# A change to a kernel

A Trainium2 kernel in Tile. Each change is traced through the code before it is run; then its result is given, and at the end why.

## The inputs

From the reference program:

~~~python
D_MODEL = 1024
BATCH = 1
SEQ = 512
DEPTH = 1
CHUNK = 64
Q_BLOCK = 128
A_HEADS = 8
A_HEAD_DIM = 64
A_WIDTH = A_HEADS * A_HEAD_DIM
B_HEADS = 8
B_Q_RANK = 256
B_KV_RANK = 128
B_NOPE = 64
B_ROPE = 32
B_V_DIM = 64
B_WIDTH = B_HEADS * B_V_DIM
ROPE_BASE = 10000.0
FFN_HIDDEN = 2816
NORM_EPS = 1e-6
NEG_INF = -1e30
IN_SIZES = (A_WIDTH, A_WIDTH, A_WIDTH, A_HEADS, B_Q_RANK, B_KV_RANK, B_ROPE, D_MODEL, D_MODEL)
IN_WIDTH = 3 * A_WIDTH + A_HEADS + B_Q_RANK + B_KV_RANK + B_ROPE + 2 * D_MODEL
kernel_name = "hybrid_fox_mla_gated_block"
_drawn_inputs = setup_inputs
def setup_inputs(seed: int = 0) -> dict:
    key = jax.random.key(seed)
    ks = jax.random.split(key, 20)
    f32 = jnp.float32
    def w(k, shape, fan_in):
        return jax.random.normal(k, shape, f32) * (fan_in ** -0.5)
    def gain(k, shape):
        return 1.0 + 0.05 * jax.random.normal(k, shape, f32)
    x = jax.random.normal(ks[0], (BATCH, SEQ, D_MODEL), f32)
    offsets = jax.random.randint(ks[1], (BATCH, 1), 0, 100000, dtype=jnp.int32)
    positions = offsets + jnp.arange(SEQ, dtype=jnp.int32)[None, :]
    return {
        "x": x,
        "positions": positions,
        "norm_mix_g": gain(ks[2], (DEPTH, D_MODEL)),
        "w_in": w(ks[3], (DEPTH, D_MODEL, IN_WIDTH), D_MODEL),
        "b_forget": jax.random.uniform(ks[4], (DEPTH, A_HEADS), f32, 1.0, 5.0),
        "q_a_norm_g": gain(ks[5], (DEPTH, B_Q_RANK)),
        "w_q_up": w(ks[6], (DEPTH, B_Q_RANK, B_HEADS * (B_NOPE + B_ROPE)), B_Q_RANK),
        "kv_a_norm_g": gain(ks[7], (DEPTH, B_KV_RANK)),
        "w_kv_up": w(ks[8], (DEPTH, B_KV_RANK, B_HEADS * (B_NOPE + B_V_DIM)), B_KV_RANK),
        "w_branch_a": w(ks[9], (DEPTH, A_WIDTH, D_MODEL), A_WIDTH),
        "w_branch_b": w(ks[10], (DEPTH, B_WIDTH, D_MODEL), B_WIDTH),
        "b_gate": 0.02 * jax.random.normal(ks[11], (DEPTH, 2 * D_MODEL), f32),
        "w_out": w(ks[12], (DEPTH, D_MODEL, D_MODEL), D_MODEL),
        "norm_ffn_g": gain(ks[13], (DEPTH, D_MODEL)),
        "w_ffn_gate": w(ks[14], (DEPTH, D_MODEL, FFN_HIDDEN), D_MODEL),
        "w_ffn_up": w(ks[15], (DEPTH, D_MODEL, FFN_HIDDEN), D_MODEL),
        "w_ffn_down": w(ks[16], (DEPTH, FFN_HIDDEN, D_MODEL), FFN_HIDDEN),
        "norm_final_g": gain(ks[17], (D_MODEL,)),
    }
def setup_inputs(seed=0):
    import zlib
    import numpy as np
    out = dict(_drawn_inputs(seed))
    spreads = {}
    factors = {'norm_mix_g': 3.092,
     'q_a_norm_g': 8.0,
     'kv_a_norm_g': 8.0,
     'b_gate': 8.0,
     'norm_ffn_g': 6.667}
    for name, (base, spread) in spreads.items():
        noise = np.random.default_rng([zlib.crc32(name.encode()), seed]).standard_normal(out[name].shape)
        drawn = base * np.exp(spread * noise) if base else spread * noise
        out[name] = __import__('jax').numpy.asarray(drawn.astype(out[name].dtype))
    for name, factor in factors.items():
        out[name] = (out[name] * factor).astype(out[name].dtype)
    return out
~~~

## The kernel

This version passes the check below. Parts that the changes do not touch are left out, as marked.

~~~python
import math
from contextlib import ExitStack
import concourse.bass as bass
import concourse.tile as tile
from concourse import mybir
from concourse._compat import with_exitstack
F32 = mybir.dt.float32
F32R = mybir.dt.float32r
BF16 = mybir.dt.bfloat16
I32 = mybir.dt.int32
AF = mybir.ActivationFunctionType
ALU = mybir.AluOpType
AX = mybir.AxisListType
P = 128
D = 1024
S = 512
NT = S // P
KC = D // P
NH = 8
CHUNK = 64
HID = 2816
NHC = HID // P
EPS = 1e-6
NEG = -1e30
ROPE = 32
HALF = ROPE // 2
QR = 256
KVR = 128
NFA = 8
MISC0 = 3 * 512
MISCW = NFA + QR + KVR + ROPE
GATE0 = MISC0 + MISCW
SCALE_A = 64 ** -0.5
SCALE_B = 96 ** -0.5
RINT = 12582912.0
PTS = S - P
PTW = 3 * PTS + S
C_ID, C_MASK, C_INVF = 0, 128, 256
C1W = C_INVF + HALF
def _turn_constants():
    out = []
    for unit in (2.0 ** 21, 2.0 ** 11, 2.0):
        f = _frac_turn(unit)
        a = round(f * 8192.0) / 8192.0
        out.append((unit, a, f - a))
    return out
def _frac_turn(unit):
    from fractions import Fraction
    pi = Fraction(314159265358979323846264338327950288419716939937510, 10 ** 50)
    t = Fraction(int(unit)) / (2 * pi)
    return float(t - round(t))
@with_exitstack
def tile_hybrid_fox_mla_block(
    ctx: ExitStack,
    tc: tile.TileContext,
    x, xT, positions, norm_mix_gT, w_in, b_forget, q_a_norm_g, w_q_up, kv_a_norm_g, w_kv_up,
    w_branch_a, w_branch_b, b_gate, w_out, norm_ffn_g, w_ffn_gate, w_ffn_up, w_ffn_down,
    norm_final_g, cst, cst_tri, cst_rows, out,
):
    nc = tc.nc
    ctx.enter_context(nc.allow_non_contiguous_dma(reason="weight strips and broadcasts"))
    x2 = x.rearrange("b s d -> (b s) d")
    out2 = out.rearrange("b s d -> (b s) d")
    w_in, w_q_up, w_kv_up = w_in[0], w_q_up[0], w_kv_up[0]
    w_branch_a, w_branch_b, w_out = w_branch_a[0], w_branch_b[0], w_out[0]
    w_ffn_gate, w_ffn_up, w_ffn_down = w_ffn_gate[0], w_ffn_up[0], w_ffn_down[0]
    big = ctx.enter_context(tc.tile_pool(name="big", bufs=1))
    ps = ctx.enter_context(tc.tile_pool(name="ps", bufs=1, space=bass.MemoryType.PSUM))
    def u8(shape, dtype, name):
        return big.tile(shape, dtype, name=name, tag="u8", bufs=17)
    def small(shape, name, dtype=F32, bufs=2):
        return big.tile(shape, dtype, name=name, tag=name, bufs=bufs)
    def tmp(shape, name, dtype=F32):
        return big.tile(shape, dtype, name=name, tag="p", bufs=4)
    def bank(tag, name):
        return ps.tile([P, 512], F32, name=name, tag=tag, bufs=3 if tag == "a" else 5)
    def split(hi, lo, src, scale=None):
        if scale is None:
            one = nc.scalar.copy(out=hi, in_=src)
            two = nc.vector.tensor_tensor(out=lo, in0=src, in1=hi.bitcast(F32), op=ALU.subtract)
        else:
            one = nc.scalar.activation(out=hi, in_=src, func=AF.Copy, scale=scale)
            two = nc.vector.scalar_tensor_tensor(out=lo, in0=src, scalar=scale, in1=hi.bitcast(F32),
                                                 op0=ALU.mult, op1=ALU.subtract)
        if pin[1]:
            tc.keep_in_program_order(one)
            tc.keep_in_program_order(two)
    pin = [False, False]
    def matmul(*args, **kw):
        ins = nc.tensor.matmul(*args, **kw)
        if pin[0]:
            tc.keep_in_program_order(ins)
    def transpose128(*args):
        ins = nc.tensor.transpose(*args)
        if pin[0]:
            tc.keep_in_program_order(ins)
    def mm3(o, a, b, start, stop):
        matmul(o, lhsT=a[0], rhs=b[0], start=start, stop=False)
        matmul(o, lhsT=a[0], rhs=b[1], start=False, stop=False)
        matmul(o, lhsT=a[1], rhs=b[0], start=False, stop=stop)
    def weights(src, a, b, spare=False):
        raw = big.tile([P, a, b], F32, name="wraw", tag="wr", bufs=2)
        nc.sync.dma_start(out=raw, in_=src)
        return split_weights(raw, spare)
    def split_weights(raw, spare=False):
        a, b = raw.shape[1:]
        hi = big.tile([P, a, b], F32R, name="whi", tag="pt" if spare else "wh", bufs=4 if spare else 3)
        lo = big.tile([P, a, b], F32R, name="wlo", tag="pt" if spare else "wl", bufs=4 if spare else 3)
        split(hi, lo, raw)
        return hi, lo
    def keep(ins):
        if pin[1]:
            tc.keep_in_program_order(ins)
    def rsqrt(m, n, name, out=None):
        q = small([P, n], name + "_q")
        keep(nc.scalar.activation(out=q, in_=m, func=AF.Ln, scale=-1.0))
        keep(nc.scalar.activation(out=q, in_=q, func=AF.Exp, scale=-0.5))
        t = small([P, n], name + "_t")
        if n == 1:
            keep(nc.vector.scalar_tensor_tensor(out=t, in0=q, scalar=m, in1=q, op0=ALU.mult, op1=ALU.mult))
        else:
            keep(nc.vector.tensor_tensor(out=t, in0=m, in1=q, op=ALU.mult))
            keep(nc.vector.tensor_tensor(out=t, in0=t, in1=q, op=ALU.mult))
        r = small([P, n], name + "_r") if out is None else out
        keep(nc.vector.scalar_tensor_tensor(out=r, in0=t, scalar=3.0, in1=q, op0=ALU.add, op1=ALU.mult))
        return r
    def mean4(out, ss, width):
        keep(nc.vector.tensor_scalar(out=out, in0=ss, scalar1=-4.0 / width, scalar2=-4.0 * EPS, op0=ALU.mult, op1=ALU.add))
    def mean_rsqrt(parts, width, name, out=None):
        m = small([P, 1], name + "_m")
        mean4(m, parts[0], width)
        for p_ in parts[1:]:
            keep(nc.vector.scalar_tensor_tensor(out=m, in0=p_, scalar=-4.0 / width, in1=m, op0=ALU.mult, op1=ALU.add))
        return rsqrt(m, 1, name, out)
# ... lines 135 to 137 left out
    mraw = [big.tile([P, 2, MISCW], F32, name="wraw", tag="wr", bufs=2)]
    nc.scalar.dma_start(out=mraw[0][:, 0, :], in_=w_in[0:P, MISC0:GATE0])
    posr = small([P, NT], "posr", I32, bufs=1)
    nc.gpsimd.dma_start(out=posr, in_=positions.rearrange("b (t p) -> p (b t)", p=P))
    rot = big.tile([P, 26, NT * HALF], F32, name="rot", tag="pt", bufs=4)
    def rv(i):
        return rot[:, i, :]
    invf = rv(20)[:, 0:HALF]
    nc.gpsimd.dma_start(out=invf, in_=cst[:, C_INVF:])
    c1 = big.tile([P, C_INVF], F32, name="c1", tag="c1", bufs=1)
    nc.gpsimd.dma_start(out=c1, in_=cst[:, 0:C_INVF])
    stage = big.tile([P, PTW], F32, name="stage", tag="pt", bufs=4)
    tri, krow = stage[:, 0:S], stage[:, S:2 * S]
    bgr = stage[0:16, 1152:1280]
    yfa = u8([P, 4, S], F32, "yfa")
    qrt = yfa[:, 0:2, :].rearrange("p a b -> p (a b)")
    qrow = yfa[96:100, 2, :]
    rbc = [yfa[:, 3, :]]
    krs = big.tile([P, S], F32R, name="krs", tag="krs", bufs=1)
    gm = u8([P, 512], F32, "gm")
    xr = [u8([P, 2, D], F32, f"xr{i}") for i in range(2)]
    sq = xr[1].rearrange("p t (h n) -> p (t h) n", h=2)
    xf = [u8([P, 4, S], F32, f"xf{i}") for i in range(2)]
    def load_xf(k):
        nc.sync.dma_start(out=xf[k // 4][:, k % 4, :], in_=xT[k * P:(k + 1) * P, :])
    def load_rows(t):
        nc.sync.dma_start(out=xr[t // 2][:, t % 2, :], in_=x2[t * P:(t + 1) * P, :])
    mh = [u8([P, 4, MISCW], F32R, f"mhi{c}") for c in range(2)]
    ml = [u8([P, 4, MISCW], F32R, f"mlo{c}") for c in range(2)]
    def load_misc(c):
        if c == 0:
            nc.sync.dma_start(out=mraw[0][:, 1, :], in_=w_in[P:2 * P, MISC0:GATE0])
            return
        raw = big.tile([P, 2, MISCW], F32, name="wraw", tag="wr" if c < 2 else "pt", bufs=2 if c < 2 else 4)
        nc.sync.dma_start(out=raw, in_=w_in[c * 256:(c + 1) * 256, MISC0:GATE0].rearrange("(k p) n -> p k n", p=P))
        mraw.append(raw)
    graw = {}
    gw = {}
    early = [8, 9, 10, 11]
    def gate_columns(m):
        return w_in[:, GATE0 + m * P:GATE0 + (m + 1) * P].rearrange("(k p) n -> p k n", p=P)
    def load_gate(n):
        graw[n] = big.tile([P, KC, P], F32, name="wraw", tag="wr" if n < 2 else "pt", bufs=2 if n < 2 else 4)
        nc.sync.dma_start(out=graw[n], in_=gate_columns(early[n]))
    def split_gate(n):
        gw[early[n]] = split_weights(graw[n])
    def split_misc(c):
        k = 2 * (c % 2)
        split(mh[c // 2][:, k:k + 2, :], ml[c // 2][:, k:k + 2, :], mraw[c])
    zb = big.tile([P, 512], BF16, name="zb", tag="p", bufs=4)
    nc.vector.memset(zb, 0.0)
    for _ in range(12):
        matmul(bank("a", "warm"), lhsT=zb[:, 0:P], rhs=zb, start=True, stop=True)
    for ld in "f0 m0 f1 f2 m1 f3 f4 m2 f5 f6 m3 f7 w0 r0 r1 w1 r2 r3 w2".split():
        {"f": load_xf, "m": load_misc, "w": load_gate, "r": load_rows}[ld[0]](int(ld[1]))
    nc.sync.dma_start(out=gm[:, 0:QR], in_=q_a_norm_g.broadcast_to([P, QR]))
    nc.sync.dma_start(out=gm[:, QR:QR + KVR], in_=kv_a_norm_g.broadcast_to([P, KVR]))
    nc.sync.dma_start(out=gm[:, 384:384 + NFA], in_=b_forget.broadcast_to([P, NFA]))
    ident = c1[:, C_ID:C_ID + P]
    zf = rv(16)[:, 0:NT * NFA].rearrange("p (t h) -> p t h", t=NT)
    krr = rot[:, 17:19, :].rearrange("p a b -> p (a b)").rearrange("p (t f) -> p t f", t=NT)
    xTh = [u8([P, 4, S], F32R, f"xTh{i}") for i in range(2)]
    xTl = [u8([P, 4, S], F32R, f"xTl{i}") for i in range(2)]
    def xt(k, cols=slice(None)):
        return xTh[k // 4][:, k % 4, cols], xTl[k // 4][:, k % 4, cols]
    def to_features(rows, hi, lo, t, tag):
        for c in range(2):
            pt = bank(tag, "ptr")
            for j in range(4):
                transpose128(pt[:, j * P:(j + 1) * P], rows[:, (4 * c + j) * P:(4 * c + j + 1) * P], ident)
            cols = slice(t * P, (t + 1) * P)
            split(hi[c][:, :, cols], lo[c][:, :, cols], pt.rearrange("p (j n) -> p j n", j=4))
    sin = rv(19).rearrange("p (t f) -> p t f", t=NT)
    cos = rv(9).rearrange("p (t f) -> p t f", t=NT)
    def rotary_angles():
        tt, ts = nc.gpsimd.tensor_tensor, nc.gpsimd.tensor_scalar
        def stt(out, in0, scalar, in1, op0, op1):
            ts(out=mid, in0=in0, scalar1=scalar, scalar2=None, op0=op0)
            tt(out=out, in0=mid, in1=in1, op=op1)
        mid = rv(8)
        post = small([P, NT], "post", bufs=1)
        nc.gpsimd.tensor_copy(out=post, in_=posr)
        ang, dig, q0, acc, fr = rv(0), rv(1), rv(2), rv(3), rv(4)
        tt(
            out=ang.rearrange("p (t f) -> p t f", t=NT),
            in0=post.unsqueeze(2).broadcast_to([P, NT, HALF]),
            in1=invf.unsqueeze(1).broadcast_to([P, NT, HALF]), op=ALU.mult)
        for n, (unit, fa, fb) in enumerate(_turn_constants()):
            ts(out=dig, in0=ang, scalar1=1.0 / unit, scalar2=RINT, op0=ALU.mult, op1=ALU.add)
            ts(out=dig, in0=dig, scalar1=-RINT, scalar2=None, op0=ALU.add)
            stt(out=ang, in0=dig, scalar=-unit, in1=ang, op0=ALU.mult, op1=ALU.add)
            ts(out=q0, in0=dig, scalar1=fa, scalar2=RINT, op0=ALU.mult, op1=ALU.add)
            ts(out=q0, in0=q0, scalar1=-RINT, scalar2=None, op0=ALU.add)
            stt(out=fr, in0=dig, scalar=fa, in1=q0, op0=ALU.mult, op1=ALU.subtract)
            stt(out=fr, in0=dig, scalar=fb, in1=fr, op0=ALU.mult, op1=ALU.add)
            if n == 0:
                nc.gpsimd.tensor_copy(out=acc, in_=fr)
            else:
                tt(out=acc, in0=acc, in1=fr, op=ALU.add)
        stt(out=acc, in0=ang, scalar=1.0 / (2 * math.pi), in1=acc, op0=ALU.mult, op1=ALU.add)
        ts(out=q0, in0=acc, scalar1=RINT, scalar2=None, op0=ALU.add)
        ts(out=q0, in0=q0, scalar1=-RINT, scalar2=None, op0=ALU.add)
        tt(out=acc, in0=acc, in1=q0, op=ALU.subtract)
        t2, sh, ch = rv(5), rv(6), rv(7)
        tt(out=t2, in0=acc, in1=acc, op=ALU.mult)
        sc = [(-1) ** i * math.pi ** (2 * i + 1) / math.factorial(2 * i + 1) for i in range(7)]
        cc = [(-1) ** i * math.pi ** (2 * i) / math.factorial(2 * i) for i in range(8)]
        for dst, co in ((sh, sc), (ch, cc)):
            ts(out=dst, in0=t2, scalar1=co[-1], scalar2=None, op0=ALU.mult)
            for a in co[-2:0:-1]:
                stt(out=dst, in0=dst, scalar=a, in1=t2, op0=ALU.add, op1=ALU.mult)
            ts(out=dst, in0=dst, scalar1=co[0], scalar2=None, op0=ALU.add)
        tt(out=sh, in0=sh, in1=acc, op=ALU.mult)
        flat = "p t f -> p (t f)"
        stt(out=sin.rearrange(flat), in0=sh, scalar=2.0, in1=ch, op0=ALU.mult, op1=ALU.mult)
        tt(out=q0, in0=sh, in1=sh, op=ALU.mult)
        ts(out=cos.rearrange(flat), in0=q0, scalar1=-2.0, scalar2=1.0, op0=ALU.mult, op1=ALU.add)
    rotary_angles()
    nc.gpsimd.dma_start(out=bgr, in_=b_gate.rearrange("o (m p) -> (o m) p", p=P))
    nc.gpsimd.dma_start(out=tri, in_=cst_tri)
    nc.gpsimd.dma_start(out=krow[96:100, :], in_=cst_rows[:, S:])
    nc.gpsimd.dma_start(out=qrow, in_=cst_rows[:, 0:S])
    rcol = small([P, NT], "rcol", bufs=1)
    shift = small([P, 112], "shift", bufs=1)
    nc.gpsimd.memset(shift[:, 0:2], 0.0)
    pin[1] = True
    ssx = small([P, NT], "ssx", bufs=1)
    for st in "f0 k0 f1 k1 f2 m1 f3 f4 m2 f5 f6 m3 f7 t0 t1 t2 t3 r0 w0 w1".split():
        n = int(st[1])
        if st[0] == "k":
            split(mh[0][:, n, :], ml[0][:, n, :], mraw[0][:, n, :])
        elif st[0] == "m":
            split_misc(n)
        elif st[0] == "w":
            split_gate(n)
        elif st[0] == "f":
            split(xTh[n // 4][:, n % 4, :], xTl[n // 4][:, n % 4, :], xf[n // 4][:, n % 4, :], scale=gcol[:, n:n + 1])
        elif st[0] == "r":
            m = small([P, NT], "nx_m", bufs=1)
            mean4(m, ssx, D)
            rsqrt(m, NT, "nx", out=rcol)
        else:
            row = xr[n // 2][:, n % 2, :]
            tc.keep_in_program_order(nc.scalar.activation(out=row, in_=row, func=AF.Square, accum_out=ssx[:, n:n + 1]))
    pin[1] = False
    cq = u8([P, 2, 2, S], F32R, "cq")
    kvs = u8([P, 4, S], F32R, "kvs")
    pms = [bank("b", f"pm{t}") for t in range(NT)]
    def token_rms_rows():
        pr = bank("a", "prb")
        for t in range(NT):
            transpose128(pr[:, t * P:(t + 1) * P], rcol[:, t:t + 1].broadcast_to([P, P]), ident)
        nc.scalar.copy(out=rbc[0], in_=pr)
    jobs = [(t, k, p_) for k in range(6) for t in range(NT) for p_ in range(3)]
    jobs += [(t, k, p_) for t in range(NT) for k in range(6, KC) for p_ in range(3)]
    pin[0] = True
    for n, (t, k, p_) in enumerate(jobs):
        if n == 84:
            token_rms_rows()
        matmul(pms[t][:, :MISCW], lhsT=xt(k, slice(t * P, (t + 1) * P))[p_ == 2],
               rhs=(mh, ml)[p_ == 1][k // 4][:, k % 4, :], start=(k, p_) == (0, 0), stop=(k, p_) == (KC - 1, 2))
    qraw = u8([P, 2, NH * 96], F32, "qraw")
    qraw = [qraw[:, k, :] for k in range(2)]
    kvraw = big.tile([P, D], F32, name="wraw", tag="pt", bufs=4)
    for k in range(2):
        nc.sync.dma_start(out=qraw[k], in_=w_q_up[k * P:(k + 1) * P, :])
    nc.sync.dma_start(out=kvraw, in_=w_kv_up)
    def value_tiles(name):
        vt = [u8([P, 2, NH, P], F32R, f"{name}{i}") for i in range(2)]
        return [vt[t // 2][:, t % 2, :, :] for t in range(NT)]
    def put_values(v, pv, scale=None):
        src = pv.rearrange("p (h d) -> p h d", d=64)
        split(v[:, :, 0:64], v[:, :, 64:128], src, scale)
    va = []
    def project_va(n):
        if n == 0:
            va.extend(value_tiles("va"))
        w = [weights(w_in[c * 512:(c + 1) * 512, 1024 + n * 256:1280 + n * 256].rearrange("(k p) n -> p k n", p=P), 4, 256)
             for c in range(2)]
        for t in range(NT):
            pv = bank("a", "pva")
            for k in range(KC):
                mm3(pv[:, 0:256], xt(k, slice(t * P, (t + 1) * P)), (w[k // 4][0][:, k % 4, :], w[k // 4][1][:, k % 4, :]),
                    k == 0, k == KC - 1)
                yield
            put_values(va[t][:, 4 * n:4 * n + 4, :], pv[:, 0:256], rcol[:, t:t + 1])
    pp = bank("b", "pp")
    transpose128(pp[:, 0:16], bgr, ident[0:16, 0:16])
    nbg = small([P, 16], "nbg", bufs=1)
    nc.vector.tensor_scalar(out=nbg, in0=pp[:, 0:16], scalar1=-1.0, scalar2=None, op0=ALU.mult)
    gate = {}
    def gates(m):
        if m % 4 == 0:
            gate[m // 4] = u8([P, 4, S], F32, f"gate{m // 4}")
        w = gw[m] if m in gw else weights(gate_columns(m), KC, P)
        pg = bank("a", "pg")
        for k in range(KC):
            mm3(pg, (w[0][:, k, :], w[1][:, k, :]), xt(k), k == 0, k == KC - 1)
            yield
        g = gate[m // 4][:, m % 4, :]
        nc.vector.tensor_tensor(out=g, in0=pg, in1=rbc[0], op=ALU.mult)
        nc.scalar.activation(out=g, in_=g, func=AF.Exp, scale=-1.0, bias=nbg[:, m:m + 1])
        nc.gpsimd.tensor_scalar(out=g, in0=g, scalar1=1e30, scalar2=None, op0=ALU.min)
        nc.scalar.activation(out=g, in_=g, func=AF.Ln, bias=1.0)
        nc.scalar.activation(out=g, in_=g, func=AF.Exp, scale=-1.0)
    def narrow(t0, n):
        ss = small([P, 2, n], "mss")
        m = small([P, 2, n], "mm")
        for t in range(t0, t0 + n):
            jk = sq[:, 1 + t % 3, :]
            rt = rcol[:, t:t + 1]
            for j, c0, c1_ in ((0, 8, 264), (1, 264, 392)):
                keep(nc.scalar.activation(out=jk[:, c0 - 8:c1_ - 8], in_=pms[t][:, c0:c1_], func=AF.Square, scale=rt,
                                     accum_out=ss[:, j, t - t0:t - t0 + 1]))
        mean4(m[:, 0, :], ss[:, 0, :], QR)
        mean4(m[:, 1, :], ss[:, 1, :], KVR)
        q = rsqrt(m.rearrange("p j t -> p (j t)"), 2 * n, "mr").rearrange("p (j t) -> p j t", j=2)
        rr = small([P, 2, n], "rr")
        keep(nc.vector.tensor_tensor(out=rr, in0=q, in1=rcol[:, t0:t0 + n].unsqueeze(1).broadcast_to([P, 2, n]), op=ALU.mult))
        for t in range(t0, t0 + n):
            pm = pms[t]
            rt = rcol[:, t:t + 1]
            cn = cns[t] = tmp([P, QR + KVR], "cn")
            keep(nc.vector.scalar_tensor_tensor(out=cn[:, :QR], in0=pm[:, 8:264], scalar=rr[:, 0, t - t0:t - t0 + 1],
                                           in1=gm[:, 0:QR], op0=ALU.mult, op1=ALU.mult))
            keep(nc.vector.scalar_tensor_tensor(out=cn[:, QR:], in0=pm[:, 264:392], scalar=rr[:, 1, t - t0:t - t0 + 1],
                                           in1=gm[:, QR:QR + KVR], op0=ALU.mult, op1=ALU.mult))
            keep(nc.vector.tensor_scalar(out=krr[:, t, :], in0=pm[:, 392:424], scalar1=rt, scalar2=None, op0=ALU.mult))
            keep(nc.vector.scalar_tensor_tensor(out=zf[:, t, :], in0=pm[:, 0:8], scalar=rt, in1=gm[:, 384:384 + NFA],
                                           op0=ALU.mult, op1=ALU.add))
    cns = {}
    def narrow_to_features(t):
        cols = slice(t * P, (t + 1) * P)
        pt = bank("b", "ptc")
        for j in range(3):
            transpose128(pt[:, j * P:(j + 1) * P], cns[t][:, j * P:(j + 1) * P], ident)
        split(cq[:, 0, :, cols], cq[:, 1, :, cols], pt[:, :256].rearrange("p (j n) -> p j n", j=2))
        split(kvs[:, 0, cols], kvs[:, 1, cols], pt[:, 256:384])
    pre = (None for m in early for _ in gates(m))
    stages = iter([11, 0, 4, 0, 3, 0, 1, 1, 2, 0, 0, 1, 4])
    def step():
        for _ in range(next(stages, 0)):
            next(pre, None)
    kr3 = rot[:, 10:16, :].rearrange("p a b -> p (a b)").rearrange("p (t j f) -> p t j f", t=NT, j=3)
    def rotary_key():
        ra, rb = rv(8).rearrange("p (t f) -> p t f", t=NT), rv(5).rearrange("p (t f) -> p t f", t=NT)
        k1, k2 = krr[:, :, 0:HALF], krr[:, :, HALF:ROPE]
        nc.gpsimd.tensor_tensor(out=ra, in0=k1, in1=cos, op=ALU.mult)
        nc.gpsimd.tensor_tensor(out=rb, in0=k2, in1=sin, op=ALU.mult)
        nc.gpsimd.tensor_tensor(out=kr3[:, :, 0, 0:HALF], in0=ra, in1=rb, op=ALU.subtract)
        nc.gpsimd.tensor_tensor(out=ra, in0=k2, in1=cos, op=ALU.mult)
        nc.gpsimd.tensor_tensor(out=rb, in0=k1, in1=sin, op=ALU.mult)
        nc.gpsimd.tensor_tensor(out=kr3[:, :, 0, HALF:ROPE], in0=ra, in1=rb, op=ALU.add)
        for j in (1, 2):
            nc.gpsimd.tensor_copy(out=kr3[:, :, j, :], in_=kr3[:, :, 0, :])
    qn = u8([P, 2, 2, 512], F32R, "qn")
    upw = u8([P, 4, 512], F32R, "upw")
    qrw = [upw[:, c, :].rearrange("p (k n) -> p k n", k=2) for c in range(2)]
    vw = [upw[:, 2, :], upw[:, 3, :]]
    heads8 = "p (h e) -> p h e"
    def split_up():
        for k in range(2):
            src = qraw[k].rearrange(heads8, h=NH)
            split(qn[:, 0, k, :].rearrange(heads8, h=NH), qn[:, 1, k, :].rearrange(heads8, h=NH), src[:, :, 0:64])
            split(qrw[0][:, k, :].rearrange(heads8, h=NH), qrw[1][:, k, :].rearrange(heads8, h=NH), src[:, :, 64:96])
        src = kvraw.rearrange(heads8, h=NH)
        split(kvs[:, 2, :].rearrange(heads8, h=NH), kvs[:, 3, :].rearrange(heads8, h=NH), src[:, :, 0:64])
        split(vw[0].rearrange(heads8, h=NH), vw[1].rearrange(heads8, h=NH), src[:, :, 64:128])
    pin[1] = True
    narrow(0, 2)
    narrow(2, 2)
    split_gate(2)
    split_up()
    pin[1] = False
    rotary_key()
    nc.scalar.copy(out=krs[96:100, :], in_=krow[96:100, :])
    for t in range(NT):
        step()
        narrow_to_features(t)
    for t in range(NT):
        cols = slice(t * P, (t + 1) * P)
        step()
        pq = bank("b", "pq")
        for k in range(2):
            mm3(pq[:, :256], (cq[:, 0, k, cols], cq[:, 1, k, cols]), (qrw[0][:, k, :], qrw[1][:, k, :]), k == 0, k == 1)
        qs = pq[:, :256].rearrange("p (h e) -> p h e", h=NH)
        cb = cos[:, t, :].unsqueeze(1).broadcast_to([P, NH, HALF])
        sb = sin[:, t, :].unsqueeze(1).broadcast_to([P, NH, HALF])
        q1, q2 = qs[:, :, 0:HALF], qs[:, :, HALF:ROPE]
        dst = qrt[:, t * 256:(t + 1) * 256].rearrange(heads8, h=NH)
        qa = tmp([P, 4, NH, HALF], "qra")
        nc.vector.tensor_tensor(out=qa[:, 0], in0=q1, in1=cb, op=ALU.mult)
        nc.vector.tensor_tensor(out=qa[:, 1], in0=q2, in1=sb, op=ALU.mult)
        nc.vector.tensor_tensor(out=dst[:, :, 0:HALF], in0=qa[:, 0], in1=qa[:, 1], op=ALU.subtract)
        nc.vector.tensor_tensor(out=qa[:, 2], in0=q2, in1=cb, op=ALU.mult)
        nc.vector.tensor_tensor(out=qa[:, 3], in0=q1, in1=sb, op=ALU.mult)
        nc.vector.tensor_tensor(out=dst[:, :, HALF:ROPE], in0=qa[:, 2], in1=qa[:, 3], op=ALU.add)
    step()
    pk = bank("b", "pk")
    for t in range(NT):
        transpose128(pk[0:96, t * P:(t + 1) * P], kr3[:, t, :, :].rearrange("p j f -> p (j f)"), ident)
    nc.scalar.copy(out=krs[0:96, :], in_=pk[0:96, :])
    nc.vector.tensor_tensor(out=krs[64:96, :], in0=pk[64:96, :], in1=krs[64:96, :].bitcast(F32), op=ALU.subtract)
    def rotated_to_features():
        for g in range(2):
            pr = bank("b", "pr")
            for t in range(NT):
                transpose128(pr[:, t * P:(t + 1) * P], qrt[:, t * 256 + g * P:t * 256 + (g + 1) * P], ident)
            prs.append(pr)
        for g in range(2):
            split(qrh[g], qrl[g], prs[g], scale=SCALE_B)
    prs = []
    qr4 = u8([P, 4, S], F32R, "qr4")
    qrh, qrl = [qr4[:, g, :] for g in range(2)], [qr4[:, 2 + g, :] for g in range(2)]
    heads = {}
    step()
    def project_b(j):
        cols = slice(j * P, (j + 1) * P)
        two = [u8([P, 4, S], F32R, f"hb{2 * j + e}") for e in range(2)]
        pq = bank("b" if j == 0 else "a", "pqb")
        for k in range(2):
            mm3(pq, (qn[:, 0, k, cols], qn[:, 1, k, cols]), (cq[:, 0, k, :], cq[:, 1, k, :]), k == 0, k == 1)
            yield
        pk_ = bank("b" if j == 0 else "a", "pkb")
        mm3(pk_, (kvs[:, 2, cols], kvs[:, 3, cols]), (kvs[:, 0, :], kvs[:, 1, :]), True, True)
        yield
        if j == 0:
            rotated_to_features()
        for e in range(2):
            h = 2 * j + e
            hd = two[e]
            own, oth = slice(64 * e, 64 * e + 64), slice(64 - 64 * e, 128 - 64 * e)
            split(hd[own, 0, :], hd[oth, 0, :], pq[own, :], scale=SCALE_B)
            nc.gpsimd.memset(hd[oth, 2, :].bitcast(F32), 0.0)
            split(hd[own, 1, :], hd[own, 2, :], pk_[own, :])
            nc.scalar.copy(out=hd[oth, 1, :], in_=pk_[own, :])
            rows = slice(h % 4 * ROPE, (h % 4 + 1) * ROPE)
            nc.vector.tensor_copy(out=hd[0:32, 3, :], in_=qrh[h // 4][rows, :])
            nc.vector.tensor_copy(out=hd[32:64, 3, :], in_=qrl[h // 4][rows, :])
            nc.scalar.copy(out=hd[64:96, 3, :], in_=qrh[h // 4][rows, :])
            nc.gpsimd.tensor_copy(out=hd[96:100, 3, :], in_=qrow)
            heads["b", h] = hd
            yield
    def project_a(j):
        two = [u8([P, 4, S], F32R, f"ha{2 * j + e}") for e in range(2)]
        pr = []
        for base in (0, 512):
            w = weights(w_in[:, base + j * P:base + (j + 1) * P].rearrange("(k p) n -> p k n", p=P), KC, P)
            pq = bank("a", "pqa")
            for k in range(KC):
                mm3(pq, (w[0][:, k, :], w[1][:, k, :]), xt(k), k == 0, k == KC - 1)
                yield
            nc.vector.tensor_tensor(out=pq, in0=pq, in1=rbc[0], op=ALU.mult)
            pr.append(pq)
        for e in range(2):
            h = 2 * j + e
            hd = two[e]
            own, oth = slice(64 * e, 64 * e + 64), slice(64 - 64 * e, 128 - 64 * e)
            split(hd[own, 0, :], hd[oth, 0, :], pr[0][own, :], scale=SCALE_A)
            nc.scalar.mul(out=hd[0:64, 2, :], in_=pr[0][own, :], mul=SCALE_A)
            split(hd[own, 1, :], hd[0:64, 3, :], pr[1][own, :])
            nc.scalar.copy(out=hd[oth, 1, :], in_=pr[1][own, :])
            nc.gpsimd.memset(hd[64:70, 2, :].bitcast(F32), -1.0)
            nc.gpsimd.memset(hd[64:70, 3, :].bitcast(F32), 1.0)
            nc.gpsimd.dma_start(out=hd[67:70, 2, :], in_=krs[104 + h:128:8, :])
            nc.gpsimd.dma_start(out=hd[64:67, 3, :], in_=krs[104 + h:128:8, :])
            heads["a", h] = hd
        if j == 3:
            moved = big.tile([P, S], F32, name="rbc", tag="krs", bufs=1)
            nc.gpsimd.tensor_copy(out=moved, in_=rbc[0])
            rbc[0] = moved
    def block(p_, i):
        a = p_[:, i * P:(i + 1) * P]
        return bass.AP(a.tensor, a.offset, [a.ap[0], [PTS, i + 1], [1, P]])
    yf = {"a": yfa, "b": u8([P, 4, S], F32, "yfb")}
    yT = {}
    class Item:
        def __init__(self, b, h, i):
            self.b, self.h, self.i = b, h, i
            self.W = (i + 1) * P
            self.qc = slice(i * P, (i + 1) * P)
    def scores(it):
        b, h, W, qc = it.b, it.h, it.W, it.qc
        hd = heads[b, h]
        sp = it.sp = bank("b", "sp")
        matmul(sp[:, :W], lhsT=hd[:, 0, qc], rhs=hd[:, 1, :W], start=True, stop=False)
        if b == "a":
            matmul(sp[:, :W], lhsT=hd[0:70, 2, qc], rhs=hd[0:70, 3, :W], start=False, stop=True)
        else:
            matmul(sp[:, :W], lhsT=hd[:, 0, qc], rhs=hd[:, 2, :W], start=False, stop=False)
            matmul(sp[:, :W], lhsT=hd[0:100, 3, qc], rhs=krs[0:100, :W], start=False, stop=True)
    def softmax_a(it):
        W, sp = it.W, it.sp
        if it.b == "a":
            nc.vector.tensor_tensor(out=sp[:, it.qc], in0=sp[:, it.qc], in1=c1[:, C_MASK:C_MASK + P], op=ALU.add)
        nm = small([P, 1], "nm")
        nc.vector.tensor_reduce(out=nm, in_=sp[:, :W], axis=AX.X, op=ALU.max, negate=True)
        it.pe = tmp([P, S], "pe")
        it.sm = small([P, 1], "sm")
        nc.scalar.activation(out=it.pe[:, :W], in_=sp[:, :W], func=AF.Exp, bias=nm, accum_out=it.sm)
    def softmax_b(it):
        rs = small([P, 1], "rs")
        nc.vector.reciprocal(out=rs, in_=it.sm)
        nc.vector.tensor_scalar(out=it.pe[:, :it.W], in0=it.pe[:, :it.W], scalar1=rs, scalar2=None, op0=ALU.mult)
    pts = {}
    filled = {"a": 0, "b": 0}
    def transpose(it):
        i = it.i
        if i == 0:
            pts[it.b, it.h] = [big.tile([P, PTW], F32R, name=f"pt{c}", tag="pt", bufs=4) for c in "hl"]
        pth, ptl = pts[it.b, it.h]
        pt = bank("b", "pt")
        for kc in range(i + 1):
            transpose128(pt[:, kc * P:(kc + 1) * P], it.pe[:, kc * P:(kc + 1) * P], ident)
        split(block(pth, i), block(ptl, i), pt[:, :it.W].rearrange("p (k n) -> p k n", n=P))
    def values(it):
# ... lines 554 to 557 left out
        py = bank("b", "py")
# ... lines 559 to 566 left out
        nc.vector.tensor_tensor(out=yf[b][own, h // 2, :], in0=py[0:64, :], in1=ya[0:64, :], op=ALU.add)
    def branch(b, m2, done):
        src = w_branch_a if b == "a" else w_branch_b
        if m2 == 0:
# ... lines 571 to 582 left out
    def gate_of(b, m):
        m = m + (8 if b == "b" else 0)
        return gate[m // 4][:, m % 4, :]
    def done_b(m, pb):
        g = gate_of("b", m)
        nc.vector.tensor_tensor(out=g, in0=pb, in1=g, op=ALU.mult)
    mgd = {}
    def done_a(m, pb):
        if m % 4 == 0:
            mgd[m // 4] = (u8([P, 4, S], F32R, f"mgh{m // 4}"), u8([P, 4, S], F32R, f"mgl{m // 4}"))
        g = gate_of("a", m)
        nc.vector.tensor_tensor(out=g, in0=pb, in1=g, op=ALU.mult)
        nc.vector.tensor_tensor(out=g, in0=g, in1=gate_of("b", m), op=ALU.add)
        split(mgd[m // 4][0][:, m % 4, :], mgd[m // 4][1][:, m % 4, :], g)
    for _ in project_b(0):
        step()
    vb = []
    def project_vb():
        vb.extend(value_tiles("vb"))
        for t in range(NT):
            cols = slice(t * P, (t + 1) * P)
            pv = bank("b", "pvb")
            mm3(pv, (kvs[:, 0, cols], kvs[:, 1, cols]), vw, True, True)
            put_values(vb[t], pv)
            yield
# ... lines 608 to 641 left out
        def __init__(self, gens):
            self.gens = list(gens)
            self.at = 0
            self.left = sum(n * w for _, _, n, w in self.gens)
        def step(self):
            while self.at < len(self.gens):
                try:
                    next(self.gens[self.at][1])
                    self.left -= self.gens[self.at][3]
                    return
                except StopIteration:
                    self.at += 1
        def until(self, key):
            while any(k == key for k, _, _, _ in self.gens[self.at:]):
                self.step()
        def run(self, to):
            while self.left > max(to, 0.01) and self.at < len(self.gens):
                self.step()
# ... lines 660 to 675 left out
    def start(n):
        if n < len(items):
            it = items[n]
            fill.until((it.b, it.h // 2))
            if it.b == "a":
                fill.until(("v", 1))
            scores(it)
    for _ in pre:
# ... lines 684 to 714 left out
    for m2 in range(4):
        for _ in branch("a", m2, done_a):
            pass
    pin[0] = False
# ... lines 719 to 724 left out
    def hrow(t):
        return ha[t // 2][:, t % 2, :]
    hTh = [u8([P, 4, S], F32R, f"hTh{i}") for i in range(2)]
    hTl = [u8([P, 4, S], F32R, f"hTl{i}") for i in range(2)]
    def ht(k, cols=slice(None)):
        return hTh[k // 4][:, k % 4, cols], hTl[k // 4][:, k % 4, cols]
    ssh = small([P, 2 * NT], "ssh", bufs=1)
    hn = []
    for half in range(2):
        nn = slice(half * 512, (half + 1) * 512)
        wo = []
        for c in range(2):
            hi = u8([P, 4, 512], F32R, f"woh{half}{c}")
            lo = u8([P, 4, 512], F32R, f"wol{half}{c}")
            for d in range(2):
                raw = big.tile([P, 2, 512], F32, name="wraw", tag="wr", bufs=2)
# ... lines 741 to 744 left out
        for t in range(NT):
# ... lines 746 to 752 left out
            if half == 0:
                hn.append(big.tile([P, D], F32, name=f"hn{t}", tag="pt", bufs=4))
# ... lines 755 to 761 left out
    act = [u8([P, 2, 2, S], F32R, f"act{i}") for i in range(NHC // 2)]
    def strip_weights(src, s, spare=False):
        return [weights(src[c * 512:(c + 1) * 512, s * 256:(s + 1) * 256].rearrange("(k p) n -> p k n", p=P), 4, 256,
                        spare and c == 1) for c in range(2)]
    def strip(po, w, cols):
        for k in range(KC):
            for e in range(2):
                c = slice(e * P, (e + 1) * P)
                mm3(po[e][:, cols], (w[k // 4][0][:, k % 4, c], w[k // 4][1][:, k % 4, c]), ht(k, cols),
                    k == 0, k == KC - 1)
# ... lines 772 to 789 left out
    for half in range(2):
        nn = slice(half * 512, (half + 1) * 512)
        po = [bank("b" if half == 0 or t == NT - 1 else "a", "pd") for t in range(NT)]
        def step(o, s, e, t, w, c0, c1, start, stop):
            cols = slice(t * P, (t + 1) * P)
            mm3(o, (act[s][:, e, 0, cols], act[s][:, e, 1, cols]), (w[0][:, e, c0:c1], w[1][:, e, c0:c1]), start, stop)
        def load(s):
            return weights(w_ffn_down[s * 256:(s + 1) * 256, nn].rearrange("(k p) n -> p k n", p=P), 2, 512)
        def add(t, o, c0, c1, at):
            cols = slice(half * 512 + c0, half * 512 + c1)
            hv = hrow(t)[:, cols]
            nc.vector.tensor_tensor(out=hv, in0=o, in1=hv, op=ALU.add)
            jk = tmp([P, S], "jk")
            nc.scalar.activation(out=jk[:, 0:c1 - c0], in_=hv, func=AF.Square, accum_out=ssf[:, at:at + 1])
            nc.vector.tensor_tensor(out=hv, in0=hv, in1=gf[:, 1, cols], op=ALU.mult)
        NS = NHC // 2
# ... lines 806 to 837 left out
_INS = ["x", "xT", "positions", "norm_mix_gT", "w_in", "b_forget", "q_a_norm_g", "w_q_up", "kv_a_norm_g", "w_kv_up",
        "w_branch_a", "w_branch_b", "b_gate", "w_out", "norm_ffn_g", "w_ffn_gate", "w_ffn_up", "w_ffn_down",
        "norm_final_g"]
_OUT = ((1, S, D), "float32")
# ... lines 842 to 848 left out
    tri = (r[:, None] <= n[None, :]).astype(np.float32)
# ... lines 850 to 858 left out
def build(inputs):
    import numpy as _np
    import concourse.bacc as _bacc
    import concourse.tile as _tile
    from concourse import mybir as _mybir
    nc = _bacc.Bacc("TRN2", target_bir_lowering=False, num_devices=1)
    inputs = dict(inputs)
    inputs["xT"] = inputs["x"][0].T
    inputs["norm_mix_gT"] = inputs["norm_mix_g"].reshape(KC, P).T
    arrays, args = {}, []
    for name, a in [(n, inputs[n]) for n in _INS] + list(_constants().items()):
        a = _np.ascontiguousarray(a)
        arrays[f"in_{name}_dram"] = a
        args.append(nc.dram_tensor(f"in_{name}_dram", a.shape, _mybir.dt.from_np(a.dtype), kind="ExternalInput").ap())
    args.append(nc.dram_tensor("out_0_dram", _OUT[0], F32, kind="ExternalOutput").ap())
    with _tile.TileContext(nc, schedule_with_timeline_sim=True) as tc:
        tile_hybrid_fox_mla_block(tc, *args)
    return nc, arrays
def kernel(**inputs):
    from concourse.bass_utils import run_bass_kernel_spmd as _run
    nc, arrays = build(inputs)
    r = _run(nc, [arrays], core_ids=[0])
    return r.results[0]["out_0_dram"]
~~~

## The check

Each version is built for the chip and then run in the instruction-level simulator with its race detector on. The run must end, and the outputs must be finite and agree with the reference within bounds. A version can fail by a data race, a semaphore race, a deadlock, NaN or inf, wrong values, a read of memory that it has not written, or a refusal by the build. The simulator fills memory that was never written with NaN and refuses most reads of bytes that still belong to an earlier tile. Tile gives a tile its slot at its first write; tiles of one tag take their slots in the order in which the code first writes them, while other ready work may be reordered; a deadlock over slots is found when the kernel is built. The race detector takes semaphore waits and drains, with what follows from them, as order. Queue order serves between TensorE's matmuls and transposes, except in the row-tile case below; on another engine it does not order a compute instruction's write after an earlier compute instruction's read, whatever the distance. It also counts as data races, when nothing orders them, two engines on one PSUM bank and 32-partition quadrant, reads included; two matmuls from different row tiles of one tiling mode into one bank and quadrant; and two Pool instructions in which different Q7 cores both read or both write the same 16 partitions, the cores being counted from each operand's start partition. A wait on an engine's compute instruction covers its earlier compute instructions. Most reads of SBUF or PSUM bytes last written under another tensor's name are refused, padding included.

## Change 1, to the kernel above

~~~diff
--- before.py
+++ after.py
@@ -158,18 +158,23 @@
     xr = [u8([P, 2, D], F32, f"xr{i}") for i in range(2)]
     sq = xr[1].rearrange("p t (h n) -> p (t h) n", h=2)
     xf = [u8([P, 4, S], F32, f"xf{i}") for i in range(2)]
+    def load(out, in_):
+        tc.keep_in_program_order(nc.sync.dma_start(out=out, in_=in_))
     def load_xf(k):
-        nc.sync.dma_start(out=xf[k // 4][:, k % 4, :], in_=xT[k * P:(k + 1) * P, :])
+        load(out=xf[k // 4][:, k % 4, :], in_=xT[k * P:(k + 1) * P, :])
     def load_rows(t):
-        nc.sync.dma_start(out=xr[t // 2][:, t % 2, :], in_=x2[t * P:(t + 1) * P, :])
+        load(out=xr[t // 2][:, t % 2, :], in_=x2[t * P:(t + 1) * P, :])
+    nc.gpsimd.dma_start(out=bgr, in_=b_gate.rearrange("o (m p) -> (o m) p", p=P))
+    nc.gpsimd.dma_start(out=krow[96:100, :], in_=cst_rows[:, S:])
+    nc.gpsimd.dma_start(out=qrow, in_=cst_rows[:, 0:S])
     mh = [u8([P, 4, MISCW], F32R, f"mhi{c}") for c in range(2)]
     ml = [u8([P, 4, MISCW], F32R, f"mlo{c}") for c in range(2)]
     def load_misc(c):
         if c == 0:
-            nc.sync.dma_start(out=mraw[0][:, 1, :], in_=w_in[P:2 * P, MISC0:GATE0])
+            load(out=mraw[0][:, 1, :], in_=w_in[P:2 * P, MISC0:GATE0])
             return
         raw = big.tile([P, 2, MISCW], F32, name="wraw", tag="wr" if c < 2 else "pt", bufs=2 if c < 2 else 4)
-        nc.sync.dma_start(out=raw, in_=w_in[c * 256:(c + 1) * 256, MISC0:GATE0].rearrange("(k p) n -> p k n", p=P))
+        load(out=raw, in_=w_in[c * 256:(c + 1) * 256, MISC0:GATE0].rearrange("(k p) n -> p k n", p=P))
         mraw.append(raw)
     graw = {}
     gw = {}
@@ -178,7 +183,7 @@
         return w_in[:, GATE0 + m * P:GATE0 + (m + 1) * P].rearrange("(k p) n -> p k n", p=P)
     def load_gate(n):
         graw[n] = big.tile([P, KC, P], F32, name="wraw", tag="wr" if n < 2 else "pt", bufs=2 if n < 2 else 4)
-        nc.sync.dma_start(out=graw[n], in_=gate_columns(early[n]))
+        load(out=graw[n], in_=gate_columns(early[n]))
     def split_gate(n):
         gw[early[n]] = split_weights(graw[n])
     def split_misc(c):
@@ -188,11 +193,21 @@
     nc.vector.memset(zb, 0.0)
     for _ in range(12):
         matmul(bank("a", "warm"), lhsT=zb[:, 0:P], rhs=zb, start=True, stop=True)
-    for ld in "f0 m0 f1 f2 m1 f3 f4 m2 f5 f6 m3 f7 w0 r0 r1 w1 r2 r3 w2".split():
-        {"f": load_xf, "m": load_misc, "w": load_gate, "r": load_rows}[ld[0]](int(ld[1]))
-    nc.sync.dma_start(out=gm[:, 0:QR], in_=q_a_norm_g.broadcast_to([P, QR]))
-    nc.sync.dma_start(out=gm[:, QR:QR + KVR], in_=kv_a_norm_g.broadcast_to([P, KVR]))
-    nc.sync.dma_start(out=gm[:, 384:384 + NFA], in_=b_forget.broadcast_to([P, NFA]))
+    qraw = u8([P, 2, NH * 96], F32, "qraw")
+    qraw = [qraw[:, k, :] for k in range(2)]
+    kvraw = big.tile([P, D], F32, name="wraw", tag="pt", bufs=4)
+    def load_up(k):
+        if k < 2:
+            load(out=qraw[k], in_=w_q_up[k * P:(k + 1) * P, :])
+        else:
+            load(out=kvraw, in_=w_kv_up)
+    def load_gains(_):
+        load(out=gm[:, 0:QR], in_=q_a_norm_g.broadcast_to([P, QR]))
+        load(out=gm[:, QR:QR + KVR], in_=kv_a_norm_g.broadcast_to([P, KVR]))
+        load(out=gm[:, 384:384 + NFA], in_=b_forget.broadcast_to([P, NFA]))
+    for ld in "f0 m0 f1 f2 m1 f3 f4 m2 f5 f6 m3 f7 r0 r1 r2 r3 w0 g0 w1 u0 u1 w2 u2".split():
+        {"f": load_xf, "m": load_misc, "w": load_gate, "r": load_rows, "u": load_up, "g": load_gains}[ld[0]](int(ld[1]))
+    tc.keep_in_program_order(nc.gpsimd.dma_start(out=tri, in_=cst_tri))
     ident = c1[:, C_ID:C_ID + P]
     zf = rv(16)[:, 0:NT * NFA].rearrange("p (t h) -> p t h", t=NT)
     krr = rot[:, 17:19, :].rearrange("p a b -> p (a b)").rearrange("p (t f) -> p t f", t=NT)
@@ -210,59 +225,54 @@
     sin = rv(19).rearrange("p (t f) -> p t f", t=NT)
     cos = rv(9).rearrange("p (t f) -> p t f", t=NT)
     def rotary_angles():
-        tt, ts = nc.gpsimd.tensor_tensor, nc.gpsimd.tensor_scalar
-        def stt(out, in0, scalar, in1, op0, op1):
-            ts(out=mid, in0=in0, scalar1=scalar, scalar2=None, op0=op0)
-            tt(out=out, in0=mid, in1=in1, op=op1)
-        mid = rv(8)
         post = small([P, NT], "post", bufs=1)
-        nc.gpsimd.tensor_copy(out=post, in_=posr)
+        yield nc.vector.tensor_copy(out=post, in_=posr)
         ang, dig, q0, acc, fr = rv(0), rv(1), rv(2), rv(3), rv(4)
-        tt(
+        yield nc.vector.tensor_tensor(
             out=ang.rearrange("p (t f) -> p t f", t=NT),
             in0=post.unsqueeze(2).broadcast_to([P, NT, HALF]),
             in1=invf.unsqueeze(1).broadcast_to([P, NT, HALF]), op=ALU.mult)
         for n, (unit, fa, fb) in enumerate(_turn_constants()):
-            ts(out=dig, in0=ang, scalar1=1.0 / unit, scalar2=RINT, op0=ALU.mult, op1=ALU.add)
-            ts(out=dig, in0=dig, scalar1=-RINT, scalar2=None, op0=ALU.add)
-            stt(out=ang, in0=dig, scalar=-unit, in1=ang, op0=ALU.mult, op1=ALU.add)
-            ts(out=q0, in0=dig, scalar1=fa, scalar2=RINT, op0=ALU.mult, op1=ALU.add)
-            ts(out=q0, in0=q0, scalar1=-RINT, scalar2=None, op0=ALU.add)
-            stt(out=fr, in0=dig, scalar=fa, in1=q0, op0=ALU.mult, op1=ALU.subtract)
-            stt(out=fr, in0=dig, scalar=fb, in1=fr, op0=ALU.mult, op1=ALU.add)
+            yield nc.vector.tensor_scalar(out=dig, in0=ang, scalar1=1.0 / unit, scalar2=RINT, op0=ALU.mult, op1=ALU.add)
+            yield nc.vector.tensor_scalar(out=dig, in0=dig, scalar1=-RINT, scalar2=None, op0=ALU.add)
+            yield nc.vector.scalar_tensor_tensor(out=ang, in0=dig, scalar=-unit, in1=ang, op0=ALU.mult, op1=ALU.add)
+            yield nc.vector.tensor_scalar(out=q0, in0=dig, scalar1=fa, scalar2=RINT, op0=ALU.mult, op1=ALU.add)
+            yield nc.vector.tensor_scalar(out=q0, in0=q0, scalar1=-RINT, scalar2=None, op0=ALU.add)
+            yield nc.vector.scalar_tensor_tensor(out=fr, in0=dig, scalar=fa, in1=q0, op0=ALU.mult, op1=ALU.subtract)
+            yield nc.vector.scalar_tensor_tensor(out=fr, in0=dig, scalar=fb, in1=fr, op0=ALU.mult, op1=ALU.add)
             if n == 0:
-                nc.gpsimd.tensor_copy(out=acc, in_=fr)
+                yield nc.vector.tensor_copy(out=acc, in_=fr)
             else:
-                tt(out=acc, in0=acc, in1=fr, op=ALU.add)
-        stt(out=acc, in0=ang, scalar=1.0 / (2 * math.pi), in1=acc, op0=ALU.mult, op1=ALU.add)
-        ts(out=q0, in0=acc, scalar1=RINT, scalar2=None, op0=ALU.add)
-        ts(out=q0, in0=q0, scalar1=-RINT, scalar2=None, op0=ALU.add)
-        tt(out=acc, in0=acc, in1=q0, op=ALU.subtract)
+                yield nc.vector.tensor_tensor(out=acc, in0=acc, in1=fr, op=ALU.add)
+        yield nc.vector.scalar_tensor_tensor(out=acc, in0=ang, scalar=1.0 / (2 * math.pi), in1=acc, op0=ALU.mult, op1=ALU.add)
+        yield nc.vector.tensor_scalar(out=q0, in0=acc, scalar1=RINT, scalar2=None, op0=ALU.add)
+        yield nc.vector.tensor_scalar(out=q0, in0=q0, scalar1=-RINT, scalar2=None, op0=ALU.add)
+        yield nc.vector.tensor_tensor(out=acc, in0=acc, in1=q0, op=ALU.subtract)
         t2, sh, ch = rv(5), rv(6), rv(7)
-        tt(out=t2, in0=acc, in1=acc, op=ALU.mult)
+        yield nc.vector.tensor_tensor(out=t2, in0=acc, in1=acc, op=ALU.mult)
         sc = [(-1) ** i * math.pi ** (2 * i + 1) / math.factorial(2 * i + 1) for i in range(7)]
         cc = [(-1) ** i * math.pi ** (2 * i) / math.factorial(2 * i) for i in range(8)]
         for dst, co in ((sh, sc), (ch, cc)):
-            ts(out=dst, in0=t2, scalar1=co[-1], scalar2=None, op0=ALU.mult)
+            yield nc.vector.tensor_scalar(out=dst, in0=t2, scalar1=co[-1], scalar2=None, op0=ALU.mult)
             for a in co[-2:0:-1]:
-                stt(out=dst, in0=dst, scalar=a, in1=t2, op0=ALU.add, op1=ALU.mult)
-            ts(out=dst, in0=dst, scalar1=co[0], scalar2=None, op0=ALU.add)
-        tt(out=sh, in0=sh, in1=acc, op=ALU.mult)
+                yield nc.vector.scalar_tensor_tensor(out=dst, in0=dst, scalar=a, in1=t2, op0=ALU.add, op1=ALU.mult)
+            yield nc.vector.tensor_scalar(out=dst, in0=dst, scalar1=co[0], scalar2=None, op0=ALU.add)
+        yield nc.vector.tensor_tensor(out=sh, in0=sh, in1=acc, op=ALU.mult)
         flat = "p t f -> p (t f)"
-        stt(out=sin.rearrange(flat), in0=sh, scalar=2.0, in1=ch, op0=ALU.mult, op1=ALU.mult)
-        tt(out=q0, in0=sh, in1=sh, op=ALU.mult)
-        ts(out=cos.rearrange(flat), in0=q0, scalar1=-2.0, scalar2=1.0, op0=ALU.mult, op1=ALU.add)
-    rotary_angles()
-    nc.gpsimd.dma_start(out=bgr, in_=b_gate.rearrange("o (m p) -> (o m) p", p=P))
-    nc.gpsimd.dma_start(out=tri, in_=cst_tri)
-    nc.gpsimd.dma_start(out=krow[96:100, :], in_=cst_rows[:, S:])
-    nc.gpsimd.dma_start(out=qrow, in_=cst_rows[:, 0:S])
+        yield nc.vector.scalar_tensor_tensor(out=sin.rearrange(flat), in0=sh, scalar=2.0, in1=ch, op0=ALU.mult, op1=ALU.mult)
+        yield nc.vector.tensor_tensor(out=q0, in0=sh, in1=sh, op=ALU.mult)
+        yield nc.vector.tensor_scalar(out=cos.rearrange(flat), in0=q0, scalar1=-2.0, scalar2=1.0, op0=ALU.mult, op1=ALU.add)
+    angles = rotary_angles()
+    def turn(n):
+        for ins in (ins for _, ins in zip(range(n), angles)):
+            if pin[1]:
+                tc.keep_in_program_order(ins)
     rcol = small([P, NT], "rcol", bufs=1)
     shift = small([P, 112], "shift", bufs=1)
     nc.gpsimd.memset(shift[:, 0:2], 0.0)
     pin[1] = True
     ssx = small([P, NT], "ssx", bufs=1)
-    for st in "f0 k0 f1 k1 f2 m1 f3 f4 m2 f5 f6 m3 f7 t0 t1 t2 t3 r0 w0 w1".split():
+    for st in "f0 k0 f1 k1 f2 m1 f3 a1 f4 m2 a1 f5 f6 m3 a1 f7 t0 t1 a8 t2 a8 t3 r0 a9 w0".split():
         n = int(st[1])
         if st[0] == "k":
             split(mh[0][:, n, :], ml[0][:, n, :], mraw[0][:, n, :])
@@ -270,6 +280,8 @@
             split_misc(n)
         elif st[0] == "w":
             split_gate(n)
+        elif st[0] == "a":
+            turn(n)
         elif st[0] == "f":
             split(xTh[n // 4][:, n % 4, :], xTl[n // 4][:, n % 4, :], xf[n // 4][:, n % 4, :], scale=gcol[:, n:n + 1])
         elif st[0] == "r":
@@ -296,12 +308,6 @@
             token_rms_rows()
         matmul(pms[t][:, :MISCW], lhsT=xt(k, slice(t * P, (t + 1) * P))[p_ == 2],
                rhs=(mh, ml)[p_ == 1][k // 4][:, k % 4, :], start=(k, p_) == (0, 0), stop=(k, p_) == (KC - 1, 2))
-    qraw = u8([P, 2, NH * 96], F32, "qraw")
-    qraw = [qraw[:, k, :] for k in range(2)]
-    kvraw = big.tile([P, D], F32, name="wraw", tag="pt", bufs=4)
-    for k in range(2):
-        nc.sync.dma_start(out=qraw[k], in_=w_q_up[k * P:(k + 1) * P, :])
-    nc.sync.dma_start(out=kvraw, in_=w_kv_up)
     def value_tiles(name):
         vt = [u8([P, 2, NH, P], F32R, f"{name}{i}") for i in range(2)]
         return [vt[t // 2][:, t % 2, :, :] for t in range(NT)]
@@ -405,9 +411,12 @@
         split(vw[0].rearrange(heads8, h=NH), vw[1].rearrange(heads8, h=NH), src[:, :, 64:128])
     pin[1] = True
     narrow(0, 2)
+    turn(6)
+    split_gate(1)
     narrow(2, 2)
+    turn(100)
+    split_up()
     split_gate(2)
-    split_up()
     pin[1] = False
     rotary_key()
     nc.scalar.copy(out=krs[96:100, :], in_=krow[96:100, :])
~~~

### Trace

1. The diff, in order.
   - Hunk 1 adds `load`, a `nc.sync.dma_start` passed to `tc.keep_in_program_order`. `load_xf` and `load_rows` use it. The `bgr`, `krow` and `qrow` DMAs on gpsimd move up, touching `stage` (tag `pt`) and `yfa` (tag `u8`).
   - Hunks 1 and 2 put `load_misc` (tags `wr`, `pt`) and `load_gate` (tags `wr`, `pt`) through `load`.
   - Hunk 3 moves `qraw` (`u8`) and `kvraw` (`pt`) up, adds `load_up` and `load_gains` (`gm`, `u8`), changes the load list, and keeps the `tri` DMA on gpsimd in order.
   - Hunk 4 turns `rotary_angles` into a generator on Vector and drops `mid`, which was `rv(8)`.
   - Hunk 5 interleaves `a` steps and drops `w1` from the split list.
   - Hunk 6 removes the old `qraw` and `kvraw` loads.
   - Hunk 7 adds `turn(6)`, `split_gate(1)` and `turn(100)`, and puts `split_up` before `split_gate(2)`.

2. Names. The load dict calls `load_up`, whose `qraw` is already the two-view list, and `load_gains(0)`. `bgr`, `krow`, `qrow` and `tri` are views made above their new DMAs. All names are bound before use.

3. Does the generator emit every angle instruction? The yields are 2 at the start, 8 for each of three units (26), 4 for the reduction (30), 1 for `t2` (31), 1+5+1 for `sh` (38), 1+6+1 for `ch` (46), and 4 at the end (50). The turns are 1+1+1+8+8+9 = 28, then 6 makes 34, and `turn(100)` takes the last 16. `zip(range(n), angles)` draws from `range` first, so an exhausted range swallows no instruction. `sin` and `cos` are complete before `rotary_key()`. Closed.

4. Are the Vector operands legal and the arithmetic the same? All operands are SBUF views of `rot`, `post` or `posr` over 128 partitions. The positions stay below about 100,600, which fp32 holds exactly. `scalar_tensor_tensor` does the two operations that the old helper did through `mid`. `rotary_key` on gpsimd later writes `rv(5)` and `rv(8)`. `rv(5)` was read on Vector as `t2`, and Tile tracks that pair. Closed.

5. `pt`, 4 slots. First writes in code order are `rot` (the `invf` DMA), `stage` (`bgr`), raw m2, raw m3, w2, `kvraw`. The fifth needs a release, and raw m2 is released by `split_misc(2)`. The sixth takes raw m3's slot after `split_misc(3)`. Both depend on those splits being able to run.

6. `wr`, 2 slots. First writes are `mraw[0]` (the scalar DMA), raw m1, w0, w1. The w0 load, `load(out=graw[n], ...)`, therefore needs `mraw[0]` or raw m1 released. `mraw[0]` is last read by `split(mh[0][:, n, :], ml[0][:, n, :], mraw[0][:, n, :])` in steps `k0` and `k1`. Raw m1 is last read in `m1`. So the w0 DMA cannot be placed before one of those splits.

7. `u8`, 17 slots. Which first writes come before those splits in code order? `qrow` writes `yfa` (1), f0 writes `xf0` (2), f4 writes `xf1` (3), r0 writes `xr0` (4), r2 writes `xr1` (5), g0 writes `gm` (6), and u0 writes `qraw` (7). Then come the splits: f0 writes `xTh0` and `xTl0` (8, 9), k0 writes `mh0` and `ml0` (10, 11), f4 writes `xTh1` and `xTl1` (12, 13), and m2 writes `mh1` and `ml1` (14, 15). Space is not the problem, since 15 is below 17. The order is: tiles of one tag are first written in code order, so `xTh0` and `mh0` wait for the first writes of `gm` and `qraw`.

8. Can the `gm` and `qraw` DMAs go before w0? The new list is `... m3 f7 r0 r1 r2 r3 w0 g0 w1 u0 u1 w2 u2`, and every entry goes through `load`, which keeps the sync DMAs in program order. So g0 stands behind w0, and u0 stands behind w0 and w1. Following it round:
   - w0 needs a `wr` slot, hence `k0` and `k1`, or `m1`.
   - `k0` first-writes `mh[0]`, behind `gm` and `qraw` in `u8`. `m1` writes `mh[0]` at k = 2, so it needs the same tile placed, and it is pinned behind `f0` and `k0` as well.
   - `gm`'s first write is g0, kept behind w0 on sync.
   - That returns to w0. Even f0's split, the first pinned one, cannot write `xTh0`.

9. Does the same cycle exist without the change? There w0 stood before r0, r2 and the `gm` DMAs, but these were plain `nc.sync.dma_start` calls. While w0 lacked its slot, r0, r2 and the three `gm` DMAs could be placed ahead of it, after which `xTh0` and `mh0` could be written and `mraw[0]` released. `qraw`'s first write also came after all of these splits in code order. The new pin on sync removes that escape, and moving `qraw` up adds a second `u8` tile behind w0. Moving the r loads ahead of w0 takes `xr0` and `xr1` out of the cycle but leaves `gm` and `qraw` in it.

10. Could a free `wr` slot break the cycle? `bufs=2` is held by `mraw[0]` and raw m1, and both are written before w0 in that kept order. The two slots are full when w0 comes, and no other reader releases them. If `keep_in_program_order` chained across engines instead of per queue, the kept w0 would also stand before the kept splits, which is a cycle again.

11. The rest. `split_gate(1)` between the narrows takes the second of three `wh` and `wl` slots, and `split_gate(2)` the third. `gw[8]`, `gw[9]` and `gw[10]` are filled before the first `step()` draws on `pre`. `split_up` first-writes `qn` (16), `upw` (17) and `kvs` (18), and the last takes the slot of a finished tile such as `xf0`. `tri` as a kept gpsimd DMA waits on nothing here. Nothing in these places fails on its own.

12. Weighing. The only fault found is the cycle w0 → `wr` slot → `k0` → `u8` order behind `gm` and `qraw` → sync order behind w0. It rests on slot counts and code order, not on timing, so it holds on every schedule and would be met when the slots are assigned at build. What remains uncertain is how strictly the pin holds a DMA that waits for a slot. The forecast is a deadlock over slots.

Verdict before the run: it deadlocks (chance of passing: 12 in 100).

### Result

The version deadlocked.

~~~text
DeadlockException: Deadlock detected!
Tile wraw_134 (needed by I-135, InstDMACopy from kernel.py::162) is waiting for a slot of tag 'wr' of pool 'big' (bufs=2); all of that tag's slots are held by wraw_119, wraw_64.
If the tiles on a line above must be live at the same time, raise bufs= for their tag or give some of them another tag.
  line 888, in kernel: nc, arrays = build(inputs)
  line 883, in build: with _tile.TileContext(nc, schedule_with_timeline_sim=True) as tc:
~~~

## Why change 1 failed

Another version passed the same check. Against the failing version:

~~~diff
--- before.py
+++ after.py
@@ -158,8 +158,11 @@
     xr = [u8([P, 2, D], F32, f"xr{i}") for i in range(2)]
     sq = xr[1].rearrange("p t (h n) -> p (t h) n", h=2)
     xf = [u8([P, 4, S], F32, f"xf{i}") for i in range(2)]
+    pinned = [False]
     def load(out, in_):
-        tc.keep_in_program_order(nc.sync.dma_start(out=out, in_=in_))
+        ins = nc.sync.dma_start(out=out, in_=in_)
+        if pinned[0]:
+            tc.keep_in_program_order(ins)
     def load_xf(k):
         load(out=xf[k // 4][:, k % 4, :], in_=xT[k * P:(k + 1) * P, :])
     def load_rows(t):
@@ -195,17 +198,19 @@
         matmul(bank("a", "warm"), lhsT=zb[:, 0:P], rhs=zb, start=True, stop=True)
     qraw = u8([P, 2, NH * 96], F32, "qraw")
     qraw = [qraw[:, k, :] for k in range(2)]
-    kvraw = big.tile([P, D], F32, name="wraw", tag="pt", bufs=4)
+    kvraw = []
     def load_up(k):
         if k < 2:
             load(out=qraw[k], in_=w_q_up[k * P:(k + 1) * P, :])
         else:
-            load(out=kvraw, in_=w_kv_up)
+            kvraw.append(big.tile([P, D], F32, name="wraw", tag="pt", bufs=4))
+            load(out=kvraw[0], in_=w_kv_up)
     def load_gains(_):
         load(out=gm[:, 0:QR], in_=q_a_norm_g.broadcast_to([P, QR]))
         load(out=gm[:, QR:QR + KVR], in_=kv_a_norm_g.broadcast_to([P, KVR]))
         load(out=gm[:, 384:384 + NFA], in_=b_forget.broadcast_to([P, NFA]))
-    for ld in "f0 m0 f1 f2 m1 f3 f4 m2 f5 f6 m3 f7 r0 r1 r2 r3 w0 g0 w1 u0 u1 w2 u2".split():
+    for ld in "f0 m0 f1 f2 m1 f3 f4 m2 f5 f6 m3 f7 r0 r1 r2 r3 g0 w0 w1 u0 u1 w2 u2".split():
+        pinned[0] = ld[0] in "fmrg"
         {"f": load_xf, "m": load_misc, "w": load_gate, "r": load_rows, "u": load_up, "g": load_gains}[ld[0]](int(ld[1]))
     tc.keep_in_program_order(nc.gpsimd.dma_start(out=tri, in_=cst_tri))
     ident = c1[:, C_ID:C_ID + P]
@@ -406,7 +411,7 @@
             src = qraw[k].rearrange(heads8, h=NH)
             split(qn[:, 0, k, :].rearrange(heads8, h=NH), qn[:, 1, k, :].rearrange(heads8, h=NH), src[:, :, 0:64])
             split(qrw[0][:, k, :].rearrange(heads8, h=NH), qrw[1][:, k, :].rearrange(heads8, h=NH), src[:, :, 64:96])
-        src = kvraw.rearrange(heads8, h=NH)
+        src = kvraw[0].rearrange(heads8, h=NH)
         split(kvs[:, 2, :].rearrange(heads8, h=NH), kvs[:, 3, :].rearrange(heads8, h=NH), src[:, :, 0:64])
         split(vw[0].rearrange(heads8, h=NH), vw[1].rearrange(heads8, h=NH), src[:, :, 64:128])
     pin[1] = True
~~~

The refused copy, I-135, is issued by `load`. The tile wraw_134 is likely `graw[0]`, written by w0, and the holders wraw_64 and wraw_119 are likely `mraw[0]` and the raw tile of m1. Tag `wr` has two slots. One is freed only after the splits k0 and k1, or after m1.

Those splits write `mh` and `ml`, and the f0 split pinned before them writes `xTh` and `xTl`; all are tiles of tag `u8`. In code order their first writes come after those of `gm` (g0) and `qraw` (u0). Tiles of one tag are first written in code order, a rule given with the check. The change passes every sync load of the list to `tc.keep_in_program_order`, and the list reads `w0 g0 w1 u0`. So g0 and u0 stand behind w0, w0 behind the splits, and the splits behind g0 and u0. Fifteen `u8` tiles out of 17 shows that space is not the cause.

The original kernel had the same two `wr` slots, with w0 ahead of the `gm` loads, but its sync loads were plain, so they could pass a waiting w0.

In the repair, `pinned[0] = ld[0] in "fmrg"` frees w and u from the order, and g0 moves before w0. `gm` and `qraw` can then be written while w0 waits, which removes the cycle. Creating `kvraw` inside `load_up` leaves the order of first writes in `pt` unchanged and is likely incidental (not run).

On a chip. The build stops while the instructions are being ordered, so no program exists and nothing reaches a chip.

The trace in hindsight. The forecast was right. Step 8 decided it by closing the ring from w0's `wr` slot through the `u8` order to g0 and u0; step 9 gave what had protected the original kernel. Recounted, the 50 yields, turns of 28, 6 and 16, two `wr` slots and fifteen `u8` tiles hold. One detail in step 1 is false: "Hunk 5 interleaves `a` steps and drops `w1` from the split list". That string changes at the end of hunk 4; hunk 5 adds only the `elif st[0] == "a"` branch. The result settles step 12's doubt on how strictly the pin holds a DMA that waits for a slot. It leaves open step 10's conditional, whether the kept order also chains across engines; w0 blocks either way. No step rested on left-out lines.

To carry over. When loads on one queue are pinned to program order, check each load that must wait for a slot: the instructions that free the slot must not need, through the first-write order of another tag, a tile whose first write is pinned behind that load.
